# A change to a kernel

A Trainium2 kernel in raw Bass. Each change is traced through the code before it is run; then its result is given, and at the end why.

## The inputs

From the reference program:

~~~python
D_MODEL = 1024
BATCH = 1
SEQ = 512
DEPTH = 1
CONV_CH = 512
CONV_WIDTH = 31
N_HEADS = 8
N_KV_HEADS = 2
HEAD_DIM = 64
WINDOW = 128
ATTN_BLOCK = 128
N_GROUPS = 4
EXPERTS_PER_GROUP = 8
N_EXPERTS = N_GROUPS * EXPERTS_PER_GROUP
EXPERT_TOP_K = 2
D_FF_EXPERT = 512
MOE_BLOCK = 128
NORM_EPS = 1e-6
Q_DIM = N_HEADS * HEAD_DIM
KV_DIM = N_KV_HEADS * HEAD_DIM
IN_COLS = 2 * CONV_CH + Q_DIM + 2 * KV_DIM + 2 * D_MODEL
GDN_HEADS = 4
GDN_HEAD_DIM = 128
GDN_WIDTH = GDN_HEADS * GDN_HEAD_DIM
GDN_CONV = 4
GDN_CHUNK = 64
NSA_HEADS = 8
NSA_KV_GROUPS = 2
NSA_GROUP_HEADS = NSA_HEADS // NSA_KV_GROUPS
NSA_HEAD_DIM = 64
NSA_WIDTH = NSA_HEADS * NSA_HEAD_DIM
NSA_KV_WIDTH = NSA_KV_GROUPS * NSA_HEAD_DIM
CMP_BLOCK = 32
CMP_STRIDE = 16
CMP_HIDDEN = 128
SEL_BLOCK = 64
SEL_COUNT = 16
WINDOW_2 = 512
Q_BLOCK = 128
ROPE_THETA = 500000.0
ROPE_DIM = NSA_HEAD_DIM // 4
FORCED_SCORE = 1000.0
NEG_INF = -1e30
FFN_HIDDEN = -(-8 * D_MODEL // (3 * 256)) * 256
def setup_inputs(seed=0):
    out = dict(first_inputs(seed))
    for name, value in second_inputs(seed + 1).items():
        if name != "x":
            out[name + "_2"] = value
    return out
def setup_inputs(seed=0):
    import zlib
    import numpy as np
    out = dict(_drawn_inputs(seed))
    spreads = {}
    factors = {'g_mix': 3.058,
     'ln_conv_b': 3.007,
     'sinks': 4.038,
     'b_group': 8.911,
     'b_expert': 3.918,
     'mix_norm_gain_2': 4.753,
     'gdn_out_norm_gain_2': 7.884,
     'cmp_pos_k_2': 64.0,
     'cmp_pos_v_2': 64.0,
     'ffn_norm_gain_2': 13.988,
     'b_dw': 3.466}
    for name, (base, spread) in spreads.items():
        noise = np.random.default_rng([zlib.crc32(name.encode()), seed]).standard_normal(out[name].shape)
        drawn = base * np.exp(spread * noise) if base else spread * noise
        out[name] = jnp.asarray(drawn.astype(out[name].dtype))
    for name, factor in factors.items():
        out[name] = (out[name] * factor).astype(out[name].dtype)
    return out
~~~

## The kernel

This version passes the check below. Parts that the changes do not touch are left out, as marked.

~~~python
from contextlib import ExitStack
import concourse.bass as bass
from concourse import mybir
ALU = mybir.AluOpType
ACT = mybir.ActivationFunctionType
F32 = mybir.dt.float32
F32R = mybir.dt.float32r
I32 = mybir.dt.int32
U32 = mybir.dt.uint32
AX_X = mybir.AxisListType.X
P = 128
SEQ, D = 512, 1024
NT = SEQ // P
KD = D // P
# ... lines 15 to 24 left out
    def __init__(self, slabs, tiles, elems=2048):
        self.slabs, self.tiles, self.elems = slabs, tiles, elems
STAGES = {
# ... lines 28 to 34 left out
    _st.first = _s
    _s += _st.slabs
RING = {}
# ... lines 38 to 42 left out
    RING[_name] = _t
    _t += _n
def freed(b, tiles):
    return (tiles + 1 - b) // 2
# ... lines 47 to 56 left out
LEVELS = 6
CHUNK = 64
GH = 4
STEPS = [(i, g, hp, br) for i in range(NT) for g in range(2) for hp in range(2) for br in range(3)]
# ... lines 61 to 96 left out
def each_slab(eng, name, body, peel=0, some=None):
    st = STAGES[name]
    if some != "rest":
        for j in range(min(peel, st.slabs)):
            body(j, (st.first + j) // 2, (st.first + j) % 2)
    if some == "peeled":
        return
    left = st.slabs - peel
    if left // 2 >= 2:
        with eng.Fori(0, left // 2) as i:
            for u in range(peel, peel + 2):
                body(2 * i + u, i + (st.first + u) // 2, (st.first + u) % 2)
    elif left >= 2:
        for j in range(peel, peel + 2 * (left // 2)):
            body(j, (st.first + j) // 2, (st.first + j) % 2)
    if left > 0 and left % 2:
        j = st.slabs - 1
        body(j, (st.first + j) // 2, (st.first + j) % 2)
def program(nc, t):
    with ExitStack() as ctx:
        def sem(name):
            return ctx.enter_context(nc.semaphore(name))
        here = [16512]
        def place(name, shape, dt, at=None):
            n = 4
            for x in shape[1:]:
                n *= x
            if at is None:
                at = here[0]
                here[0] = (at + n + 31) // 32 * 32
            x = nc.alloc_sbuf_tensor_at(name, shape, dt, offset=at)
            place.end = (at + n + 31) // 32 * 32
            return x
# ... lines 130 to 140 left out
        raw = [place(f"raw{i}", [P, 2048], F32) for i in range(2)]
        whi = [place(f"whi{i}", [P, 2048], F32R) for i in range(2)]
        wlo = [place(f"wlo{i}", [P, 2048], F32R) for i in range(2)]
        act_at = here[0]
        acthi = place("acthi", [P, KD, SEQ], F32R)
        actlo = place("actlo", [P, KD, SEQ], F32R)
        a2_at = here[0]
# ... lines 148 to 184 left out
        proj2_at = (229344 - 29 * SEQ * 4) // 32 * 32
        proj2 = place("proj2", [P, 29, SEQ], F32, at=proj2_at)
# ... lines 187 to 192 left out
        def quads(name, at=None):
            return place(name, [P, GH, P], F32, at=at)
        S, Sg, ktok, vb, kbg, kd = [quads(n) for n in ("S", "Sg", "ktok", "vb", "kbg", "kd")]
# ... lines 196 to 226 left out
        blk = [place(f"blk{b}", [P, 16, 62], F32) for b in range(2)]
        assert here[0] <= proj2_at, (here[0], proj2_at)
# ... lines 229 to 236 stand in the diff
        hlo = place("hlo", [P, 22, SEQ], F32R)
        sgb = [place(f"sgb{b}", [P, SEQ], F32) for b in range(2)]
        hv = [place(f"hv{b}", [P, SEQ], F32) for b in range(2)]
        assert here[0] <= 229344
        outT = place("outT", [P, KD, SEQ], F32, at=act_at)
        fscr = place("fscr", [P, NT, D], F32, at=a2_at)
        goutb = place("goutb", [P, D], F32, at=act_at + 16384)
        fin = place("fin", [P, NT, D], F32, at=a2_at + 16384)
# ... lines 245 to 249 left out
        psg = ctx.enter_context(nc.psum_tensor("psg", [P, 2, 512], F32))
# ... lines 251 to 254 left out
        slab_hi = sem("slab_hi")
        slab_lo = sem("slab_lo")
        tile_full = sem("tile_full")
        tile_free = [sem(f"tile_free{i}") for i in range(2)]
# ... lines 259 to 337 left out
        conv2_made = sem("conv2_made")
# ... lines 339 to 349 left out
        merged2_made = sem("merged2_made")
        merged2_hi = sem("merged2_hi")
        merged2_lo = sem("merged2_lo")
# ... lines 353 to 358 left out
        down_used = sem("down_used")
        outT_made = sem("outT_made")
# ... lines 361 to 366 stand in the diff
            return psx[:, USES[tag][1], :]
        def begin(pe, tag):
# ... lines 369 to 398 left out
        def load_slabs(sp, name, peel=0, some=None):
            st = STAGES[name]
            def body(j, half, par):
                if not (isinstance(j, int) and st.first + j < 2):
                    sp.wait_ge(slab_lo, st.first + j - 1)
                srcs, kt = slab_src(name, j)
                dst = raw[par][:, 0:st.elems].rearrange("p (k c) -> p k c", k=kt)
                for h, src in enumerate(srcs):
                    part = dst[:, :, h * P:(h + 1) * P] if name == "gate_up" else dst[:, h * kt // 2:(h + 1) * kt // 2, :]
                    sp.dma_start(part, src).then_inc(slab_loaded[par], 16)
            each_slab(sp, name, body, peel, some)
        def slab_after(name, j):
            if j + 1 < STAGES[name].slabs:
# ... lines 412 to 414 left out
        def split_hi(act, elems, half, par, free):
            act.wait_ge(slab_loaded[par], 32 * half + 32)
# ... lines 417 to 429 stand in the diff
        def half_of(base_tile, per, j):
            return base_tile // 2 + (per // 2) * j
        def next_hi(act, name, j, half, par):
            st = STAGES[name]
            free = RING[name] + st.tiles * j
            if isinstance(j, int):
                nxt = slab_after(name, j)
                if nxt is None:
                    return
                s = STAGES[nxt[0]].first + nxt[1]
                split_hi(act, STAGES[nxt[0]].elems, s // 2, s % 2, 0 if s < 2 else free)
            else:
                split_hi(act, st.elems, half + (1 if par else 0), 1 - par, free)
        def each_slab_act(act, name, body, peel=0):
            st = STAGES[name]
            def both(j, half, par):
                next_hi(act, name, j, half, par)
# ... lines 447 to 458 left out
            for j in range(max(peel, st.slabs - last), st.slabs):
                both(j, (st.first + j) // 2, (st.first + j) % 2)
        def features_by_tokens(pe, name, xhi, xlo, peel=0, after=None):
            st = STAGES[name]
            kt = 4 if st.tiles == 4 else 8
            def body(j, half, par):
                pe.wait_ge(slab_lo, st.first + j + 1)
                wh = whi[par][:, 0:st.elems].rearrange("p (k c) -> p k c", k=kt)
                wl = wlo[par][:, 0:st.elems].rearrange("p (k c) -> p k c", k=kt)
                for f in range(st.tiles):
                    b = (RING[name] + f) % 2
                    pe.wait_ge(tile_free[b], half_of(RING[name] + f, st.tiles, j))
                    c = slice(f * P, (f + 1) * P)
                    for k in range(kt):
                        pe.matmul(psg[:, b, :], wl[:, k, c], xhi[:, k, :], start=(k == 0), stop=False)
                        pe.matmul(psg[:, b, :], wh[:, k, c], xlo[:, k, :], start=False, stop=False)
                        mm = pe.matmul(psg[:, b, :], wh[:, k, c], xhi[:, k, :], start=False, stop=(k == kt - 1))
                    mm.then_inc(tile_full, 1)
# ... lines 477 to 482 stand in the diff
                pe.wait_ge(slab_lo, st.first + j + 1)
                wh = whi[par][:, :].rearrange("p (k c) -> p k c", k=8)
                wl = wlo[par][:, :].rearrange("p (k c) -> p k c", k=8)
                for i in range(NT):
                    b = (RING[name] + i) % 2
                    pe.wait_ge(tile_free[b], half_of(RING[name] + i, st.tiles, j))
                    c = slice(i * P, (i + 1) * P)
                    for k in range(8):
                        pe.matmul(psg[:, b, 0:256], xlo[:, k, c], wh[:, k, :], start=(k == 0), stop=False)
                        pe.matmul(psg[:, b, 0:256], xhi[:, k, c], wl[:, k, :], start=False, stop=False)
                        mm = pe.matmul(psg[:, b, 0:256], xhi[:, k, c], wh[:, k, :], start=False, stop=(k == 7))
                    mm.then_inc(tile_full, 1)
            each_slab(pe, name, body)
# ... lines 496 to 510 left out
        def transposes_of(pe, name, src, made, count):
            pe.wait_ge(made, count)
            for k in range(KD):
# ... lines 514 to 518 left out
                mm.then_inc(tile_full, 1)
        def route(dve, link):
# ... lines 521 to 526 left out
            dve.wait_ge(tile_full, T + 1)
# ... lines 528 to 575 left out
            dve.wait_ge(tile_full, T + 1)
# ... lines 577 to 652 left out
        def block2_pe(pe):
            mm_ = pe.matmul
            transposes_of(pe, "xn2", xn2, xn2_made, NT)
            for b in range(2):
# ... lines 657 to 663 stand in the diff
                mm_(bank(("l2", k)), one[:, :], c4[k % 2][:, :], start=True, stop=True).then_inc(x_full, 1)
            begin(pe, "smalltok")
            pe.wait_ge(rows_made, 3)
            for i in range(NT):
                mm = pe.transpose(bank("smalltok")[:, icols(i)], smallT[:, icols(i)], ident[:, :])
            mm.then_inc(x_full, 1)
            pe.wait_ge(const2_in, 48)
# ... lines 671 to 677 stand in the diff
            features_by_tokens(pe, "nsa_out", act2hi[:, 4:8, :], act2lo[:, 4:8, :])
            pe.wait_ge(merged2_lo, 8)
            tokens_by_features(pe, "out2", acthi, actlo)
            transposes_of(pe, "xnf", xnf, xnf_made, NT)
            for b in range(2):
                pe.wait_ge(tile_free[b], freed(b, RING["xnf"] + 8))
            features_by_tokens(pe, "gate_up", acthi, actlo)
            for b in range(2):
                pe.wait_ge(tile_free[b], freed(b, RING["down"]))
            acc = [psg[:, 0, :], psg[:, 1, :]] + [psx[:, b, :] for b in range(6)]
            first = STAGES["down"].first
            def down_slab(j, par, start=False, stop=False):
                pe.wait_ge(slab_lo, first + j + 1)
                wh = whi[par][:, :].rearrange("p (k c) -> p k c", k=2)
                wl = wlo[par][:, :].rearrange("p (k c) -> p k c", k=2)
                pe.wait_ge(h_lo, 2 * j + 2)
                for kk in range(2):
                    xh = hhi[:, bass.ds(2 * j + kk, 1), :].rearrange("p a c -> p (a c)")
                    xl = hlo[:, bass.ds(2 * j + kk, 1), :].rearrange("p a c -> p (a c)")
                    for d in range(8):
                        c = slice(d * P, (d + 1) * P)
                        pe.matmul(acc[d], wl[:, kk, c], xh, start=start and kk == 0, stop=False)
                        pe.matmul(acc[d], wh[:, kk, c], xl, start=False, stop=False)
                        mm = pe.matmul(acc[d], wh[:, kk, c], xh, start=False, stop=stop and kk == 1)
                mm.then_inc(down_used, 1)
            down_slab(0, first % 2, start=True)
            with pe.Fori(0, 4) as i:
                for u in range(1, 3):
                    down_slab(2 * i + u, (first + u) % 2)
            down_slab(9, (first + 9) % 2)
            down_slab(10, (first + 10) % 2, stop=True)
            pe.wait_ge(outT_made, 8)
            for i in range(NT):
                for h in range(2):
                    T = RING["outT"] + 2 * i + h
                    pe.wait_ge(tile_free[T % 2], T // 2)
# ... lines 714 to 719 stand in the diff
            hb = [slice(h * P, (h + 1) * P) for h in range(GH)]
            begin(pe, ("gc", i))
# ... lines 722 to 725 left out
            for h in range(GH):
                mm = mm_(bank(("beta", i))[:, hb[h]], sel[0:4, h, :], smallT[0:4, c], start=True, stop=True)
# ... lines 728 to 733 stand in the diff
                    mm = pe.transpose(bank(tag)[:, hb[h]], proj2[:, slot0 + h, c], ident[:, :])
                mm.then_inc(x_full, 1)
            begin(pe, ("AT", i))
            read_done(pe, ("beta", i))
            for h in range(GH):
                mm = mm_(bank(("AT", i))[:, hb[h]], proj2[:, 4 + h, c], kbT[:, h, :], start=True, stop=True)
            mm.then_inc(x_full, 1)
            begin(pe, ("QK", i))
            for h in range(GH):
                mm = mm_(bank(("QK", i))[:, hb[h]], proj2[:, 4 + h, c], proj2[:, h, c], start=True, stop=True)
# ... lines 744 to 749 left out
            for l in range(1, LEVELS):
                begin(pe, ("P1", i, l))
                pe.wait_ge(gdn_pool, (LEVELS - 1) * i + l)
                if l == 1:
                    read_done(pe, ("D0", i))
                else:
                    read_done(pe, ("P2", i, l - 1))
# ... lines 757 to 762 stand in the diff
                if l < LEVELS - 1:
                    begin(pe, ("P2", i, l))
                    for h in range(GH):
                        mm = mm_(bank(("P2", i, l))[:, hb[h]], DT[:, h, :], P1s[:, h, :], start=True, stop=True)
                    mm.then_inc(x_full, 1)
                begin(pe, ("P3", i, l))
# ... lines 769 to 774 stand in the diff
            for h in range(GH):
                mm = mm_(bank(("wT", i))[:, hb[h]], kbg[:, h, :], DT[:, h, :], start=True, stop=True)
# ... lines 777 to 781 left out
            for a in range(2):
                r = slice(CHUNK * a, CHUNK * a + CHUNK)
# ... lines 784 to 812 left out
        def nsa_pe(pe):
            mm_ = pe.matmul
            pe.wait_ge(const3_in, 160)
            for k, s_ in enumerate(ROPED):
                begin(pe, ("rope", k))
                mm_(bank(("rope", k)), rotp[:, :], proj2[:, s_, :], start=True, stop=True).then_inc(x_full, 1)
# ... lines 819 to 838 left out
            def scores2(n):
                i, g, hp, br = STEPS[n]
                W = keys_of(br, i)
                for par, tag in enumerate((("sc", n), ("sc2", n))):
                    r = slice(64 * par, 64 * par + 64)
                    begin(pe, tag)
                    k = (kcd, kds, kdw)[br][r, g, 0:W]
                    mm_(bank(tag)[:, 0:W], proj2[r, 17 + 2 * g + hp, icols(i)], k, start=True, stop=True).then_inc(x_full, 1)
# ... lines 847 to 851 left out
            scores2(0)
            scores2(1)
            for n, (i, g, hp, br) in enumerate(STEPS):
                pe.wait_ge(scale_made, n + 1)
                cs = chunks_T(i, br)
                for ci, tiles in enumerate(cs):
                    tag = ("pT", n, ci)
                    begin(pe, tag)
                    for jj, j in enumerate(tiles):
                        for par in range(2):
                            o = slice((2 * jj + par) * P, (2 * jj + par + 1) * P)
                            if br == 0:
                                mm = mm_(bank(tag)[0:31, o], pr[n % 2][:, par, 0:31], scale[n % 2][:, par, :],
                                         start=True, stop=True)
                            else:
# ... lines 867 to 874 stand in the diff
                o = bank(("o", i, g))[0:64, 256 * hp:256 * hp + 256]
                tiles = [0] if br == 0 else range(i + 1)
# ... lines 877 to 884 left out
        def block2_act(act, link):
            A = act.activation
# ... lines 887 to 890 left out
            each_slab_act(act, "small2", lambda j, half, par: None)
            act.wait_ge(tile_full, T + 1)
            A(smallT, psg[:, T % 2, :], ACT.Copy).then_inc(tile_free[T % 2], 1)
            tile_read(act, T)
            A(smallT[0:4, :], smallT[0:4, :], ACT.Sigmoid).then_inc(rows_made, 1)
            A(smallT[64:88, :], smallT[64:88, :], ACT.Sigmoid).then_inc(rows_made, 1)
            a0 = VEC["a_log"][0]
            A(stat[32:36, 141:142], vec[32:36, a0:a0 + 1], ACT.Exp).then_inc(small_act, 1)
            act.wait_ge(small_dve, 1)
# ... lines 900 to 909 stand in the diff
                A(c4[k % 2][:, :], proj2[:, k, :], ACT.Square).then_inc(l2_sq, 1)
                filled(act, ("l2", k))
# ... lines 912 to 917 stand in the diff
                gdn_act_tile(act, i)
            nsa_act(act)
# ... lines 920 to 931 stand in the diff
            upper_tiles(act, "xnf", "ffn_gain", xnf_hi)
            def gated(j, half, par):
                T = RING["gate_up"]
                b = par
                act.wait_ge(tile_full, T + 2 * j + 1)
                if not isinstance(j, int) or j >= 2:
                    act.wait_ge(h_made, j - 1)
                A(sgb[b][:, :], psg[:, T % 2, :], ACT.Silu).then_inc(tile_free[T % 2], 1)
                act.wait_ge(h_made, j + 1)
                A(hhi[:, bass.ds(j, 1), :].rearrange("p a c -> p (a c)"), hv[b][:, :], ACT.Copy).then_inc(h_hi, 1)
            each_slab_act(act, "gate_up", gated, 2)
            first = STAGES["down"].first
            def down_hi(j, used, half, par):
                if used is None:
                    act.wait_ge(tile_full, RING["down"])
                else:
                    act.wait_ge(down_used, used)
                act.wait_ge(slab_loaded[par], 32 * half + 32)
                A(whi[par][:, :], raw[par][:, :], ACT.Copy).then_inc(slab_hi, 1)
# ... lines 951 to 957 left out
            for d in range(4):
                A(outT[:, d, :], acc[d], ACT.Copy).then_inc(outT_made, 1)
            norm_act(act, 5, hres, lambda e: e.wait_ge(x4_made, 1), fscr)
        def upper_tiles(act, name, gain, made):
            for k in range(KD):
                T = RING[name] + k
                act.wait_ge(tile_full, T + 1)
                act.activation(acthi[:, k, :], psg[:, T % 2, :], ACT.Copy, scale=vc(gain, k)).then_inc(made, 1)
        def lower_tiles(dve, name, gain, made):
            for k in range(KD):
                T = RING[name] + k
                dve.wait_ge(made, k + 1)
                dve.scalar_tensor_tensor(out=actlo[:, k, :], in0=psg[:, T % 2, :], scalar=vc(gain, k),
                                         in1=acthi[:, k, :].bitcast(F32), op0=ALU.mult, op1=ALU.subtract)\
                   .then_inc(tile_free[T % 2], 1)
        def evacuate(act, name, dst, slot0, func):
            def body(j, half, par):
                for f in range(2):
                    T = RING[name] + f
                    act.wait_ge(tile_full, T + 2 * j + 1)
# ... lines 978 to 983 stand in the diff
            A(gcb[:, :, :], heads(bank(("gc", i))), ACT.Copy).then_inc(seen(("gc", i)), 1)
            read_done(act, ("gc", i))
            A(egc[:, :, :], gcb[:, :, :], ACT.Exp).then_inc(Q["egc"], 1)
            A(gle, gcb[:, :, CHUNK - 1:P:CHUNK], ACT.Exp).then_inc(Q["gle"], 1)
            filled(act, ("ktok", i))
            A(ktok[:, :, :], heads(bank(("ktok", i))), ACT.Copy).then_inc(seen(("ktok", i)), 1)
            act.wait_ge(Q["dsc_in"], 2 * i + 2)
            A(DSC, DSC, ACT.Exp).then_inc(Q["dsc"], 1)
            act.wait_ge(Q["dec_in"], 4 * i + 4)
            A(decS[:, :, :], decS[:, :, :], ACT.Exp).then_inc(Q["dec"], 1)
            filled(act, ("D0", i))
            A(Dm[:, :, :], heads(bank(("D0", i))), ACT.Copy).then_inc(seen(("D0", i)), 1)
# ... lines 996 to 1001 stand in the diff
            A(u_[:, :, :], heads(bank(("u", i))), ACT.Copy).then_inc(seen(("u", i)), 1)
            filled(act, ("O", i))
            act.wait_ge(Q["S"], 2 * i + 3)
            for h in range(GH):
                A(Sg[:, h, :], bank(("O", i))[:, h * P:(h + 1) * P], ACT.Square,
                  accum_out=SS2[:, h:h + 1]).then_inc(Q["sq"], 1)
            act.wait_ge(Q["var"], i + 1)
            A(SD2, VAR2, ACT.Sqrt).then_inc(Q["sd"], 1)
        def nsa_act(act):
            A = act.activation
            for tag, dst in (("vslc", vtS), ("vwin", vtW)):
                filled(act, tag)
                A(dst[:, :, :], heads(bank(tag)), ACT.Copy).then_inc(seen(tag), 1)
            for b, tag in enumerate(("hidk", "hidv")):
                filled(act, tag)
                A(hid[:, b, :], bank(tag)[:, 0:62], ACT.Silu).then_inc(seen(tag), 1)
            filled(act, "kc")
            A(kcd[:, :, :], bank("kc")[:, 0:62].rearrange("p (g n) -> p g n", n=31), ACT.Copy, scale=0.125)\
                .then_inc(seen("kc"), 1)
            filled(act, "vc")
            A(vct[0:31, :, :], bank("vc")[0:31, 0:128].rearrange("p (g d) -> p g d", d=64), ACT.Copy)\
                .then_inc(seen("vc"), 1)
            def exps(n):
                i, g, hp, br = STEPS[n]
                W = keys_of(br, i)
                b = n % 2
                act.wait_ge(sm_max, n + 1)
# ... lines 1029 to 1034 stand in the diff
                for ci, tiles in enumerate(chunks_T(i, br)):
                    tag = ("pT", n, ci)
                    filled(act, tag)
                    if br == 0:
                        A(prT[n % 2][0:31, 0, :, :], bank(tag)[0:31, 0:256].rearrange("p (a c) -> p a c", c=P), ACT.Copy)\
                            .then_inc(seen(tag), 1)
                    else:
                        m = len(tiles)
                        A(prT[n % 2][:, tiles[0]:tiles[0] + m, :, :],
                          bank(tag)[:, 0:256 * m].rearrange("p (j a c) -> p j a c", a=2, c=P), ACT.Copy)\
# ... lines 1045 to 1050 stand in the diff
            dve.wait_ge(norm_rs, 3)
            dve.wait_ge(gf_in, 16)
            for i in range(NT):
# ... lines 1054 to 1062 left out
            r = slice(32, 36)
# ... lines 1064 to 1071 left out
            for f in range(12):
# ... lines 1073 to 1075 left out
                if f:
                    dve.wait_ge(conv2_made, 4 * f)
                TS(y, x, w[3], None, ALU.mult).then_inc(conv2_made, 1)
                for s_ in range(1, 4):
                    dve.wait_ge(conv2_made, 4 * f + s_)
                    STT(out=y[:, s_:SEQ], in0=x[:, 0:SEQ - s_], scalar=w[3 - s_], in1=y[:, s_:SEQ], op0=ALU.mult,
                        op1=ALU.add).then_inc(conv2_made, 1)
            for k in range(8):
                read_done(dve, ("l2", k))
                link(dve.reciprocal(l2r[k % 2][:, :], l2r[k % 2][:, :]))
                STT(out=proj2[:, k, :], in0=proj2[:, k, :], scalar=(128.0 ** -0.5 if k < 4 else 1.0),
# ... lines 1087 to 1095 left out
                gdn_dve_tile(dve, link, i)
            nsa_dve_(dve, link)
            dve.wait_ge(branch_hi, 1)
# ... lines 1099 to 1118 stand in the diff
            dve.sem_inc(x3_made, 1)
            norm_dve(dve, 4)
            dve.wait_ge(norm_rs, 5)
# ... lines 1122 to 1124 left out
            def hidden(j, half, par):
                T = RING["gate_up"]
                b = par
                dve.wait_ge(tile_full, T + 2 * j + 2)
# ... lines 1129 to 1131 left out
                TT(hv[b][:, :], psg[:, 1 - T % 2, :], sgb[b][:, :], ALU.mult).then_inc(h_made, 1)
# ... lines 1133 to 1135 left out
                TT(hlo[:, bass.ds(j, 1), :].rearrange("p a c -> p (a c)"), hv[b][:, :],
                   hhi[:, bass.ds(j, 1), :].rearrange("p a c -> p (a c)").bitcast(F32), ALU.subtract).then_inc(h_lo, 1)
# ... lines 1138 to 1142 left out
            for i in range(NT):
                for h in range(2):
                    T = RING["outT"] + 2 * i + h
                    dve.wait_ge(tile_full, T + 1)
                    dst = hres[:, i, 512 * h:512 * h + 512]
                    TT(dst, dst, psg[:, T % 2, :], ALU.add).then_inc(tile_free[T % 2], 1)
            for b in range(2):
                dve.wait_ge(tile_free[b], freed(b, RING["outT"] + 8))
# ... lines 1151 to 1157 left out
        def add_product(dve, name):
            def body(j, half, par):
                for i in range(NT):
                    T = RING[name] + i
                    dve.wait_ge(tile_full, T + 4 * j + 1)
                    dst = hres[:, i, bass.ds(256 * j, 256)]
                    dve.tensor_tensor(dst, dst, psg[:, T % 2, 0:256], ALU.add).then_inc(tile_free[T % 2], 1)
            each_slab(dve, name, body)
        def gdn_dve_tile(dve, link, i):
# ... lines 1167 to 1170 left out
            TT(kbT[:, :, :], proj2[:, 4:8, c], heads(bank(("beta", i))), ALU.mult).then_inc(seen(("beta", i)), 1)
            read_done(dve, ("gc", i))
            for a in range(2):
                r = slice(CHUNK * a, CHUNK * a + CHUNK)
                TT(DSC[r, :], gcb[r, :, CHUNK * a + CHUNK - 1], gct[r, :], ALU.subtract).then_inc(Q["dsc_in"], 1)
            for h in range(GH):
                TS(decS[:, h, :], gcb[:, h, :], gct[:, h:h + 1], 0.0, ALU.subtract, ALU.min).then_inc(Q["dec_in"], 1)
            dve.wait_ge(Q["egc"], i + 1)
            TT(qgT[:, :, :], proj2[:, 0:4, c], egc[:, :, :], ALU.mult).then_inc(Q["qgT"], 1)
# ... lines 1180 to 1203 left out
            for l in range(1, LEVELS):
                if l < LEVELS - 1:
                    filled(dve, ("P2", i, l))
                    TT(Dm[:, :, :], Dm[:, :, :], heads(bank(("P2", i, l))), ALU.subtract).then_inc(seen(("P2", i, l)), 1)
                    read_done(dve, ("P2", i, l))
                filled(dve, ("P3", i, l))
                TT(DT[:, :, :], DT[:, :, :], heads(bank(("P3", i, l))), ALU.subtract).then_inc(seen(("P3", i, l)), 1)
# ... lines 1211 to 1225 left out
                dve.sem_inc(Q["S"], 1)
# ... lines 1227 to 1238 left out
        def nsa_dve_(dve, link):
# ... lines 1240 to 1252 left out
            for b, s_ in enumerate((21, 22)):
                for g in range(2):
                    for par in range(2):
                        for m in range(2):
                            src = proj2[64 * g:64 * g + 64, s_, :].rearrange("p (n r two) -> p two r n", r=8, two=2)
                            pos = posT[64 * par:64 * par + 64, b, 8 * m:8 * m + 8].unsqueeze(2).to_broadcast([64, 8, 31])
                            dst = blk[b][64 * par:64 * par + 64, 8 * m:8 * m + 8, 31 * g:31 * g + 31]
                            if par == g:
                                TT(dst, src[:, par, :, m:m + 31], pos, ALU.add).then_inc(Q2["blk"], 1)
                            else:
                                link(TS(dst, src[:, par, :, m:m + 31], 1.0, None, ALU.mult))
                                TT(dst, dst, pos, ALU.add).then_inc(Q2["blk"], 1)
# ... lines 1265 to 1310 left out
        def _(sp):
            sp.dma_start(hres[:, :, :], t["x"].rearrange("(i p) d -> p i d", p=P)).then_inc(x_in, 16)
            for dst, src in ((vec, t["vec"]), (ident, t["ident"]), (relneg, t["relneg"]), (tri, t["tri"]),
                             (desc, t["desc"])):
                sp.dma_start(dst[:, :], src).then_inc(const_in, 16)
# ... lines 1316 to 1395 left out
            for dst, src in ((gmask[:, :, :], t["gmask"]), (sel[:, :, :], t["sel"])):
                sp.dma_start(dst, src).then_inc(const2_in, 16)
# ... lines 1398 to 1417 left out
        def _(pool):
# ... lines 1419 to 1423 left out
            split_lo(pool, "in1", 2)
            split_lo(pool, "gates1")
            split_lo(pool, "attn_out")
            split_lo(pool, "conv_out")
            split_lo(pool, "out1")
            split_lo(pool, "small2")
# ... lines 1430 to 1435 left out
            pool.wait_ge(over_done, 1)
            for c in range(2 * NT):
                pool.indirect_dma_start(out=yg[c][:, :], out_offset=None, in_=ys_dram,
# ... lines 1439 to 1445 stand in the diff
                        pool.wait_ge(gdn_at, i + 1)
# ... lines 1447 to 1452 stand in the diff
        def _(act):
            steps = [0]
            def link(ins):
                steps[0] += 1
                ins.then_inc(act_step, 1)
                act.wait_ge(act_step, steps[0])
            norm_act(act, 0, hres, lambda e: e.wait_ge(x_in, 16), xn)
            act.wait_ge(const_in, 128)
            for k in range(KD):
                act.wait_ge(tile_full, RING["xn1"] + k + 1)
                act.activation(acthi[:, k, :], psg[:, k % 2, :], ACT.Copy, scale=vc("g_mix", k)).then_inc(hi_made, 1)
            split_hi(act, 2048, 0, 0, 0)
            def copy_tiles(j, half, par):
                for f in range(2):
                    T = RING["in1"] + f
                    act.wait_ge(tile_full, T + 2 * j + 1)
                    act.activation(proj[:, 2 * j + f, :], psg[:, T % 2, :], ACT.Sigmoid if 2 <= j < 4 else ACT.Copy)\
# ... lines 1470 to 1480 left out
            def unit_probsT(u):
# ... lines 1482 to 1485 left out
                act.activation(pT[u % 2][:, 0:W // P, :], psx[:, 2:2 + W // P, :], ACT.Copy).then_inc(probsT_copied, 1)
            def gates_and_unit(j, half, par):
                for f in range(2):
                    T = RING["gates1"] + 2 * j + f
                    act.wait_ge(tile_full, T + 1)
                    act.activation(proj[:, 14 + 2 * j + f, :], psg[:, T % 2, :], ACT.Copy).then_inc(tile_free[T % 2], 1)
# ... lines 1492 to 1500 left out
            for b in range(2):
                act.wait_ge(tile_free[b], freed(b, RING["attn_out"]))
            act.activation(proj[:, 22:30, :], proj[:, 22:30, :], ACT.Sigmoid).then_inc(gates_sig, 1)
            act.wait_ge(heads_copied, 16)
            act.activation(acthi[:, 4:8, :], attnT[:, :, :], ACT.Copy).then_inc(attn_hi, 1)
# ... lines 1506 to 1508 left out
            act.activation(proj[:, 14:22, :], proj[:, 14:22, :], ACT.Sigmoid).then_inc(gates_sig, 1)
# ... lines 1510 to 1517 left out
            act.activation(acthi[:, 0:4, :], proj[:, 0:4, :], ACT.Copy).then_inc(conv_split, 1)
            next_hi(act, "attn_out", 1, *slab_place("attn_out", 1))
            def merged_upper(j, half, par):
                for f in range(4):
                    act.wait_ge(merged_made, 4 * j + f + 1)
                    act.activation(act2hi[:, 4 * j + f, :], proj[:, 14 + 4 * j + f, :], ACT.Copy).then_inc(merged_hi, 1)
# ... lines 1524 to 1526 left out
            for k in range(0, KD, 2):
                T = RING["xnffn"] + k
                act.wait_ge(tile_full, T + 1)
                act.activation(xtT[:, k, :], psg[:, T % 2, :], ACT.Copy).then_inc(tile_free[T % 2], 1)
            T = RING["router"]
            act.wait_ge(tile_full, T + 1)
# ... lines 1533 to 1538 left out
            def expert_act(e, b, stored, sems, full_gu, full_y, store=True):
                s_gu, s_sg, s_hmT_full, s_hmT, s_y, s_yo = sems
                act.wait_ge(s_gu, e + 1)
                act.activation(sg[64:128, :], psx[0:64, full_gu, :], ACT.Silu).then_inc(s_sg, 1)
# ... lines 1543 to 1548 left out
                act.activation(yo[b][:, :], psx[:, full_y, :], ACT.Copy).then_inc(s_yo, 1)
# ... lines 1550 to 1566 left out
        def _(pe):
# ... lines 1568 to 1606 left out
            def attention_steps(j, f):
                if f == 0:
                    if j == 0:
                        for b in range(2):
                            pe.wait_ge(tile_free[b], freed(b, RING["gates1"]))
# ... lines 1612 to 1643 left out
            for b in range(2):
                pe.wait_ge(tile_free[b], freed(b, T))
            for k in range(KD):
                mm = pe.matmul(psg[0:36, T % 2, :], wr[:, k, :], xtT[:, k, :], start=(k == 0), stop=(k == KD - 1))
            mm.then_inc(tile_full, 1)
            T = RING["router_t"]
            pe.wait_ge(tile_free[1 - T % 2], freed(1 - T % 2, T))
            for i in range(NT):
                mm = pe.transpose(psg[:, T % 2, 36 * i:36 * i + 36], rt[0:36, i, :], ident[0:36, 0:36])
            mm.then_inc(tile_full, 1)
# ... lines 1654 to 1657 left out
            pe.matmul(psg[:, T % 2, 128:256], one[:, :], rt[:, 11, :], start=True, stop=True).then_inc(tile_full, 1)
# ... lines 1659 to 1685 left out
            def expert_pe(e, b, half, last=False, first=False):
# ... lines 1687 to 1692 left out
                pe.wait_ge(wd_in[b], 16 * half + 16)
# ... lines 1694 to 1718 left out
        def _(dve):
            steps = [0]
            def link(ins):
                steps[0] += 1
                ins.then_inc(dve_step, 1)
                dve.wait_ge(dve_step, steps[0])
# ... lines 1725 to 1736 left out
            for b in range(2):
                dve.wait_ge(tile_free[b], freed(b, RING["in1"] + 8))
# ... lines 1739 to 1754 left out
            for b in range(2):
                dve.wait_ge(tile_free[b], freed(b, RING["gates1"]))
# ... lines 1757 to 1812 left out
            def gated_attention(fs):
                for f in fs:
                    T = RING["attn_out"] + f
                    dve.wait_ge(tile_full, T + 1)
# ... lines 1817 to 1834 left out
            for b in range(2):
                dve.wait_ge(tile_free[b], freed(b, RING["attn_out"] + 8))
            dve.wait_ge(gates_sig, 2)
            for f in range(8):
                T = RING["conv_out"] + f
                dve.wait_ge(tile_full, T + 1)
# ... lines 1841 to 1848 left out
            def add_residual(j, half, par):
                for i in range(NT):
                    T = RING["out1"] + i
                    dve.wait_ge(tile_full, T + 4 * j + 1)
                    dst = hres[:, i, bass.ds(256 * j, 256)]
                    dve.tensor_tensor(dst, dst, psg[:, T % 2, 0:256], ALU.add).then_inc(tile_free[T % 2], 1)
            each_slab(dve, "out1", add_residual)
            dve.wait_ge(tile_free[0], freed(0, RING["out1"] + 16))
            dve.wait_ge(tile_free[1], freed(1, RING["out1"] + 16))
# ... lines 1858 to 1864 left out
            for k in range(1, KD, 2):
                T = RING["xnffn"] + k
                dve.wait_ge(tile_full, T + 1)
                dve.tensor_copy(xtT[:, k, :], psg[:, T % 2, :]).then_inc(tile_free[T % 2], 1)
# ... lines 1869 to 1902 left out
def host_arrays(i):
# ... lines 1904 to 1934 left out
    half = 8
# ... lines 1936 to 1982 left out
~~~

## The check

Each version is built for the chip and then run in the instruction-level simulator with its race detector on. The run must end, and the outputs must be finite and agree with the reference within bounds. A version can fail by a data race, a semaphore race, a deadlock, NaN or inf, wrong values, a read of memory that it has not written, or a refusal by the build. The simulator fills memory that was never written with NaN and refuses most reads of bytes that still belong to an earlier tile. The race detector takes semaphore waits and drains, with what follows from them, as order. Queue order serves between TensorE's matmuls and transposes, except in the row-tile case below; on another engine it does not order a compute instruction's write after an earlier compute instruction's read, whatever the distance. It also counts as data races, when nothing orders them, two engines on one PSUM bank and 32-partition quadrant, reads included; two matmuls from different row tiles of one tiling mode into one bank and quadrant; and two Pool instructions in which different Q7 cores both read or both write the same 16 partitions, the cores being counted from each operand's start partition. A wait on an engine's compute instruction covers its earlier compute instructions. Most reads of SBUF or PSUM bytes last written under another tensor's name are refused, padding included.

## Change 1, to the kernel above

~~~diff
--- before.py
+++ after.py
@@ -229,8 +229,6 @@
         pr = [place(f"pr{b}", [P, 2, SEQ], F32, at=w1_at + 4096 * b) for b in range(2)]
         scale = [place(f"scale{b}", [P, 2, P], F32, at=w1_at + 16384 + 1024 * b) for b in range(2)]
         prT = [place(f"prT{b}", [P, 4, 2, P], F32, at=w1_at + 8192 + 4096 * b) for b in range(2)]
-        mg = place("mg", [P, 16, SEQ], F32, at=a2_at + 32768)
-        assert a2_at + 32768 + 32768 <= proj2_at + 8 * 2048, (a2_at, proj2_at)
         xnf = place("xnf", [P, NT, D], F32, at=a2_at)
         here[0] = a2_at
         hhi = place("hhi", [P, 22, SEQ], F32R)
@@ -361,6 +359,8 @@
         x4_made = sem("x4_made")
         gout_in = sem("gout_in")
         out_made = sem("out_made")
+        values_made = sem("values_made")
+        gates2_made = sem("gates2_made")
         out_stored = sem("out_stored")
         SLOPES = [2.0 ** -(h + 1) for h in range(8)]
         def bank(tag):
@@ -417,13 +417,13 @@
             if not (isinstance(free, int) and free == 0):
                 act.wait_ge(tile_full, free)
             act.activation(whi[par][:, 0:elems], raw[par][:, 0:elems], ACT.Copy).then_inc(slab_hi, 1)
-        def split_lo(pool, name, peel=0):
+        def split_slab_lo(pool, name, j, par):
             st = STAGES[name]
-            def body(j, half, par):
-                pool.wait_ge(slab_hi, st.first + j + 1)
-                pool.tensor_tensor(wlo[par][:, 0:st.elems], raw[par][:, 0:st.elems],
-                                   whi[par][:, 0:st.elems].bitcast(F32), ALU.subtract).then_inc(slab_lo, 1)
-            each_slab(pool, name, body, peel)
+            pool.wait_ge(slab_hi, st.first + j + 1)
+            pool.tensor_tensor(wlo[par][:, 0:st.elems], raw[par][:, 0:st.elems],
+                               whi[par][:, 0:st.elems].bitcast(F32), ALU.subtract).then_inc(slab_lo, 1)
+        def split_lo(pool, name, peel=0, some=None):
+            each_slab(pool, name, lambda j, half, par: split_slab_lo(pool, name, j, par), peel, some)
         def slab_place(name, j):
             n = STAGES[name].first + j
             return n // 2, n % 2
@@ -477,6 +477,30 @@
                     if after is not None:
                         after(j, f)
             each_slab(pe, name, body, peel if after is None else st.slabs)
+        def product_part(pe, name, n, xhi, xlo):
+            tile, quarter = n // 4, n % 4
+            T, j = RING[name] + tile, tile // 2
+            par = slab_place(name, j)[1]
+            if quarter == 0:
+                pe.wait_ge(slab_lo, STAGES[name].first + j + 1)
+                pe.wait_ge(tile_free[T % 2], T // 2)
+            wh = whi[par][:, :].rearrange("p (k c) -> p k c", k=8)
+            wl = wlo[par][:, :].rearrange("p (k c) -> p k c", k=8)
+            c = slice(tile % 2 * P, (tile % 2 + 1) * P)
+            for k in (2 * quarter, 2 * quarter + 1):
+                pe.matmul(psg[:, T % 2, :], wl[:, k, c], xhi[:, k, :], start=(k == 0), stop=False)
+                pe.matmul(psg[:, T % 2, :], wh[:, k, c], xlo[:, k, :], start=False, stop=False)
+                mm = pe.matmul(psg[:, T % 2, :], wh[:, k, c], xhi[:, k, :], start=False, stop=(k == 7))
+            if quarter == 3:
+                mm.then_inc(tile_full, 1)
+        def part_out(act, name, n, dst):
+            if n % 4 == 3:
+                tile = n // 4
+                T = RING[name] + tile
+                act.wait_ge(tile_full, T + 1)
+                act.activation(proj2[:, dst(tile), :], psg[:, T % 2, :], ACT.Copy).then_inc(tile_free[T % 2], 1)
+                if tile % 2 and tile // 2 + 1 < STAGES[name].slabs:
+                    next_hi(act, name, tile // 2 + 1, *slab_place(name, tile // 2 + 1))
         def tokens_by_features(pe, name, xhi, xlo):
             st = STAGES[name]
             def body(j, half, par):
@@ -657,7 +681,8 @@
                 pe.wait_ge(tile_free[b], freed(b, RING["xn2"] + 8))
             features_by_tokens(pe, "small2", acthi, actlo)
             features_by_tokens(pe, "in2q", acthi, actlo)
-            features_by_tokens(pe, "in2n", acthi, actlo)
+            for n in range(8):
+                product_part(pe, "in2n", n, acthi, actlo)
             for k in range(8):
                 begin(pe, ("l2", k))
                 pe.wait_ge(l2_sq, k + 1)
@@ -671,7 +696,6 @@
             for i in range(NT):
                 gdn_pe(pe, i)
             nsa_pe(pe)
-            features_by_tokens(pe, "in2m", acthi, actlo)
             pe.wait_ge(branch_lo, 1)
             features_by_tokens(pe, "gdn_out", act2hi, act2lo)
             pe.wait_ge(branch_lo, 2)
@@ -714,6 +738,14 @@
                     for d in range(4):
                         mm = pe.transpose(psg[:, T % 2, d * P:(d + 1) * P], outT[:, 4 * h + d, icols(i)], ident[:, :])
                     mm.then_inc(tile_full, 1)
+        def gdn_part(i, l):
+            return 8 + 8 * i + 2 * (l - 1)
+        def nsa_parts(n):
+            return range(n + (n + 2) // 3, n + 1 + (n + 3) // 3)
+        def gate_slot(f):
+            return f if f < 8 else (f + 4 if f < 13 else f + 8)
+        def gates2(f):
+            return proj2[:, gate_slot(f), :]
         def gdn_pe(pe, i):
             mm_ = pe.matmul
             c = icols(i)
@@ -728,6 +760,7 @@
             mm.then_inc(x_full, 1)
             if i == 0:
                 pe.wait_ge(l2_made, 8)
+                pe.wait_ge(values_made, 1)
             for tag, slot0 in ((("ktok", i), 4), (("vtok", i), 8)):
                 begin(pe, tag)
                 for h in range(GH):
@@ -757,6 +790,8 @@
                 for h in range(GH):
                     mm = mm_(bank(("P1", i, l))[:, hb[h]], AL[l % 2][:, h, :], Dm[:, h, :], start=True, stop=True)
                 mm.then_inc(x_full, 1)
+                if l < LEVELS - 1:
+                    product_part(pe, "in2n", gdn_part(i, l), acthi, actlo)
                 read_done(pe, ("P1", i, l))
                 if l > 1:
                     read_done(pe, ("P3", i, l - 1))
@@ -769,6 +804,8 @@
                 for h in range(GH):
                     mm = mm_(bank(("P3", i, l))[:, hb[h]], P1s[:, h, :], DT[:, h, :], start=True, stop=True)
                 mm.then_inc(x_full, 1)
+                if l < LEVELS - 1:
+                    product_part(pe, "in2n", gdn_part(i, l) + 1, acthi, actlo)
             begin(pe, ("wT", i))
             read_done(pe, ("P3", i, LEVELS - 1))
             pe.wait_ge(Q["scaled"], 3 * i + 3)
@@ -867,8 +904,11 @@
                                 mm = mm_(bank(tag)[:, o], pr[n % 2][:, par, icols(j)], scale[n % 2][:, par, :],
                                          start=True, stop=True)
                     mm.then_inc(x_full, 1)
-                    if ci == 0 and n + 2 < len(STEPS):
-                        scores2(n + 2)
+                    if ci == 0:
+                        if n + 2 < len(STEPS):
+                            scores2(n + 2)
+                        for part in nsa_parts(n):
+                            product_part(pe, "in2m", part, acthi, actlo)
                 read_done(pe, ("pT", n, len(cs) - 1))
                 if hp == 0 and br == 0:
                     begin(pe, ("o", i, g))
@@ -900,10 +940,11 @@
             link(A(rowt[1][32:36, :], rowt[1][32:36, :], ACT.Exp, scale=-1.0))
             A(rowt[1][32:36, :], rowt[1][32:36, :], ACT.Ln, bias=one[32:36, 0:1]).then_inc(small_act, 1)
             evacuate(act, "in2q", proj2, 1, ACT.Copy)
-            evacuate(act, "in2n", proj2, 17, ACT.Copy)
-            act.wait_ge(conv2_made, 48)
-            link(A(proj2[:, 0:12, :], proj2[:, 0:12, :], ACT.Silu))
-            link(A(proj2[:, 13:17, :], proj2[:, 13:17, :], ACT.Silu))
+            act.wait_ge(conv2_made, 32)
+            link(A(proj2[:, 0:8, :], proj2[:, 0:8, :], ACT.Silu))
+            next_hi(act, "in2n", 0, *slab_place("in2n", 0))
+            for n in range(8):
+                part_out(act, "in2n", n, attention_slot)
             for k in range(8):
                 if k >= 2:
                     filled(act, ("l2", k - 2))
@@ -912,6 +953,11 @@
                 if k >= 2:
                     act.wait_ge(l2_made, k - 1)
                 A(l2r[k % 2][:, :], bank(("l2", k)), ACT.Sqrt, bias=stat[:, 140:141]).then_inc(seen(("l2", k)), 1)
+            act.wait_ge(conv2_made, 48)
+            for b in range(2):
+                act.wait_ge(tile_free[b], freed(b, RING["in2n"]))
+            A(proj2[:, 8:12, :], proj2[:, 8:12, :], ACT.Silu).then_inc(values_made, 1)
+            A(proj2[:, 13:17, :], proj2[:, 13:17, :], ACT.Silu).then_inc(values_made, 1)
             read_done(act, "smalltok")
             A(EGCT.rearrange("p (i h) -> p i h", h=4), smalltok[:, :, 32:36], ACT.Exp).then_inc(small_act, 1)
             for i in range(NT):
@@ -920,12 +966,15 @@
             act.wait_ge(nsa_done, 1)
             A(act2hi[:, 0:4, :], proj2[:, 8:12, :], ACT.Copy).then_inc(branch_hi, 1)
             A(act2hi[:, 4:8, :], proj2[:, 17:21, :], ACT.Copy).then_inc(branch_hi, 1)
-            evacuate(act, "in2m", mg, 0, ACT.Sigmoid)
+            for b in range(2):
+                act.wait_ge(tile_free[b], freed(b, RING["gdn_out"]))
+            for a, b in ((0, 8), (12, 17), (21, 24)):
+                A(proj2[:, a:b, :], proj2[:, a:b, :], ACT.Sigmoid).then_inc(gates2_made, 1)
             each_slab_act(act, "gdn_out", lambda j, half, par: None)
             def merged_upper(j, half, par):
                 for f in range(4):
                     act.wait_ge(merged2_made, 4 * j + f + 1)
-                    A(acthi[:, 4 * j + f, :], mg[:, 4 * j + f, :], ACT.Copy).then_inc(merged2_hi, 1)
+                    A(acthi[:, 4 * j + f, :], gates2(4 * j + f), ACT.Copy).then_inc(merged2_hi, 1)
             each_slab_act(act, "nsa_out", merged_upper)
             each_slab_act(act, "out2", lambda j, half, par: None)
             norm_act(act, 4, hres, lambda e: e.wait_ge(x3_made, 1), xnf)
@@ -978,6 +1027,8 @@
                     act.activation(dst[:, bass.ds(slot0 + 2 * j + f, 1), :].rearrange("p a c -> p (a c)"),
                                    psg[:, T % 2, :], func).then_inc(tile_free[T % 2], 1)
             each_slab_act(act, name, body)
+        def attention_slot(f):
+            return 17 + f
         def gdn_act_tile(act, i):
             A = act.activation
             filled(act, ("gc", i))
@@ -996,6 +1047,9 @@
             for l in range(1, LEVELS):
                 filled(act, ("P1", i, l))
                 A(P1s[:, :, :], heads(bank(("P1", i, l))), ACT.Copy).then_inc(seen(("P1", i, l)), 1)
+                if l > 1:
+                    for n in range(2):
+                        part_out(act, "in2n", gdn_part(i, l - 1) + n, attention_slot)
             filled(act, ("wT", i))
             A(nwT[:, :, :], heads(bank(("wT", i))), ACT.Copy, scale=-1.0).then_inc(seen(("wT", i)), 1)
             filled(act, ("u", i))
@@ -1029,6 +1083,7 @@
                 for par, tag in enumerate((("sc", n), ("sc2", n))):
                     A(pr[b][:, par, 0:W], bank(tag)[:, 0:W], ACT.Exp, bias=stat[:, 220 + 2 * b + par:221 + 2 * b + par],
                       accum_out=stat[:, 224 + 2 * b + par:225 + 2 * b + par]).then_inc(seen(tag), 1)
+            next_hi(act, "in2m", 0, *slab_place("in2m", 0))
             exps(0)
             exps(1)
             for n, (i, g, hp, br) in enumerate(STEPS):
@@ -1045,6 +1100,11 @@
                             .then_inc(seen(tag), 1)
                 if n + 2 < len(STEPS):
                     exps(n + 2)
+                if n > 0:
+                    for part in nsa_parts(n - 1):
+                        part_out(act, "in2m", part, gate_slot)
+            for part in nsa_parts(len(STEPS) - 1):
+                part_out(act, "in2m", part, gate_slot)
         def block2_dve(dve, link):
             TT, TS, STT = dve.tensor_tensor, dve.tensor_scalar, dve.scalar_tensor_tensor
             norm_dve(dve, 2)
@@ -1099,20 +1159,19 @@
             TT(act2lo[:, 0:4, :], proj2[:, 8:12, :], act2hi[:, 0:4, :].bitcast(F32), ALU.subtract).then_inc(branch_lo, 1)
             dve.wait_ge(branch_hi, 2)
             TT(act2lo[:, 4:8, :], proj2[:, 17:21, :], act2hi[:, 4:8, :].bitcast(F32), ALU.subtract).then_inc(branch_lo, 1)
-            for b in range(2):
-                dve.wait_ge(tile_free[b], freed(b, RING["gdn_out"]))
+            dve.wait_ge(gates2_made, 3)
             for f in range(8):
                 T = RING["gdn_out"] + f
                 dve.wait_ge(tile_full, T + 1)
-                TT(mg[:, f, :], psg[:, T % 2, :], mg[:, f, :], ALU.mult).then_inc(tile_free[T % 2], 1)
+                TT(gates2(f), psg[:, T % 2, :], gates2(f), ALU.mult).then_inc(tile_free[T % 2], 1)
             for f in range(8):
                 T = RING["nsa_out"] + f
                 dve.wait_ge(tile_full, T + 1)
-                TT(mg[:, 8 + f, :], psg[:, T % 2, :], mg[:, 8 + f, :], ALU.mult).then_inc(tile_free[T % 2], 1)
+                TT(gates2(8 + f), psg[:, T % 2, :], gates2(8 + f), ALU.mult).then_inc(tile_free[T % 2], 1)
                 tile_read(dve, T)
-                TT(mg[:, f, :], mg[:, f, :], mg[:, 8 + f, :], ALU.add).then_inc(merged2_made, 1)
+                TT(gates2(f), gates2(f), gates2(8 + f), ALU.add).then_inc(merged2_made, 1)
                 dve.wait_ge(merged2_hi, f + 1)
-                TT(actlo[:, f, :], mg[:, f, :], acthi[:, f, :].bitcast(F32), ALU.subtract).then_inc(merged2_lo, 1)
+                TT(actlo[:, f, :], gates2(f), acthi[:, f, :].bitcast(F32), ALU.subtract).then_inc(merged2_lo, 1)
             add_product(dve, "out2")
             for b in range(2):
                 dve.wait_ge(tile_free[b], freed(b, RING["out2"] + 16))
@@ -1439,7 +1498,7 @@
                                         in_offset=bass.IndirectOffsetOnAxis(ap=idx[:, 8 + c:9 + c], axis=0))\
                     .then_inc(rows_gathered[c], 16)
             split_lo(pool, "in2q")
-            split_lo(pool, "in2n")
+            split_lo(pool, "in2n", 3, "peeled")
             for i in range(NT):
                 for l in range(1, LEVELS):
                     if l == 1:
@@ -1447,6 +1506,8 @@
                     if l > 2:
                         filled(pool, ("P1", i, l - 2))
                     pool.tensor_tensor(AL[l % 2][:, :, :], AT[:, :, :], gm(2 + l), ALU.mult).then_inc(gdn_pool, 1)
+                if i < 2:
+                    split_slab_lo(pool, "in2n", 3 + i, slab_place("in2n", 3 + i)[1])
             for name in ("in2m", "gdn_out", "nsa_out", "out2", "gate_up", "down"):
                 split_lo(pool, name)
         @block.scalar
~~~

### Trace

1. The hunks, in order.
 - `mg` (16 × 512 F32 at `a2_at + 32768`) and its assert go.
 - Semaphores `values_made` and `gates2_made` come.
 - `split_lo` is divided into `split_slab_lo` plus a loop with `some`.
 - `product_part` (PE) and `part_out` (ACT) are new: a quarter of a tile's 24 matmuls into `psg[:, T % 2, :]`, and its evacuation to `proj2`.
 - PE: in2n becomes eight parts before `l2`; the in2m call after `nsa_pe` goes.
 - Index helpers `gdn_part`, `nsa_parts`, `gate_slot`, `gates2` come.
 - `gdn_pe`: a wait on `values_made`, and two parts for each l below 5. `nsa_pe`: `nsa_parts(n)` at each step.
 - ACT: Silu is split into 0:8, 8:12 and 13:17; in2m's sigmoid is done in `proj2` after NSA; `merged_upper` reads `gates2`. `gdn_act_tile` and `nsa_act` gain `part_out`.
 - DVE: `mg` becomes `gates2`.
 - Pool: three in2n slabs early, slabs 3 and 4 after GDN tiles 0 and 1.

2. Do the parts cover each stage? In2n: 8 early, then `8 + 8 * i + 2 * (l - 1)`: i=0, l=1 gives 8, 9; i=1, l=1 gives 16; i=3, l=4 gives 38, 39. That is 40 parts, 10 tiles, 5 slabs. NSA widths give 512 + 6·128 = 1280 columns, 10 tiles, and Pool's 3 + 2 slabs agree. In2m: n=0 gives range(0,2), n=1 gives 2, n=2 gives 3, n=3 gives 4, 5; n=47 gives range(63,64). That is 64 parts, 16 tiles, as `mg` had.

3. Is one accumulation kept whole across quarters? Quarter 0 starts with `start=(k == 0)`, quarter 3 ends with `stop=(k == 7)`. The matmuls between them go to `bank(...)` in `psx`. While in2n and in2m run, `psg` is used by the tile ring only, and tiles alternate banks. The Trainium skill's PSUM page says `first_mm` clears only its own bank's bits, so the open sum survives.

4. Bank reuse: `pe.wait_ge(tile_free[T % 2], T // 2)`. Of the tiles before T, T // 2 have T's parity, for even and odd T alike. ACT's `tile_full, T + 1` precedes its read. No bank meets two engines.

5. Slab pipeline for in2n. `next_hi(act, "in2n", 0)` splits slab 1, slab 0 having been split by in2q's last step. After tile 1, `next_hi(1)` splits slab 2; after tile 3, slab 3; after tile 5, slab 4; after tile 7, in2m slab 0; after tile 9, `5 < 5` is false. Each split waits for `tile_full` at `RING + 2j`, so the old contents of that `whi` parity have been used. In2m goes likewise: `next_hi(0)` in `nsa_act` splits slab 1, and the one after tile 13 splits gdn_out slab 0.

6. Can Pool and ACT wait for each other in GDN? Tile 3 is parts 12 to 15, i=0, l=3 and 4; ACT frees it at l=5, after `filled(("P1", 0, 5))`, and then splits slab 3. Pool's five `AL` products for i=0 precede its wait for that slab, so P1 at l=5 can run. PE first needs slab 3 at part 24, i=2, l=1. Slab 4 comes in the same way at i=1 and is needed at part 32, i=3. The peeled slab 2 needs only tile 1, before GDN. No cycle.

7. NSA progress. PE at step n issues pT, then `scores2(n + 2)`, then its parts. ACT at step n does `exps(n + 2)` and then the parts of n − 1. A tile starting at part 4t needs tile t − 2, finished at part 4t − 5, some three or more steps back; ACT's step there needs pT products and scores already issued. Slab j+1 is split after tile 2j − 1 and needed at tile 2j + 2. Closed.

8. SP's order lies in left-out lines. In2m slab 0 formerly loaded before GDN, since the old in2n evacuation split it there; now its load waits for in2n slab 3's lower half, made inside GDN. Would anything GDN needs be queued behind it? Two of the three `const2` loads are at the printed `sel` lines, ahead of the left-out tail; whether any slab load of in2m stands earlier is not shown, and no printed line puts one there.

9. Silu order. `conv2_made` 32 means f = 0 to 7 are done at four increments each. From step 1's slots, the raw values start at slot 1 and the convolution for f reads slot f + 1 and writes slot f, on the evidence of `evacuate(..., 1, ...)` and the 0:12 Silu. So convolutions 8 to 11 touch slots 8 to 12, and Silu on 0:8 is free of them. Silu on 8:12 waits for 48. Silu on 13:17 reads ACT's own evacuation; the `tile_free` waits up to `RING["in2n"]` order that. PE's v transposes come after `values_made` 1. DVE's use of slots 13 to 16 comes after later ACT increments (`Q["sd"]`), which cover the earlier instruction.

10. Who orders NSA's reads of slots 17 to 26, now written during GDN? The last write, tile 9, is at ACT i=3, l=5, before `nwT`, `u_` and `Q["sd"]`. DVE's output tile needs `Q["sd"]`, and PE's scan must have `nwT`; its waits are in left-out lines that the diff does not change. Both cover tile 9, so `rope` and `blk` read settled data.

11. Do gate writes in NSA destroy live slots? Gates go to 0–7, 12–16 and 21–23. Slots 0–7 are last read by GDN tile 3, on PE and DVE. ACT's first gate write follows `sm_max` from DVE, whose NSA work follows GDN's, and `tile_full` from PE. That covers slots 13–16 also. Slots 21 and 22 feed `blk`, and 23 a rope, all ahead of the first scores; tile 13, slot 21, starts at part 52, about n=38. GDN output (8–11) and NSA queries and output (17–20) are left alone. Whether a left-out NSA buffer overlays those slots is not shown.

12. Are in2m's inputs alive? `acthi` and `actlo` had to last until after NSA before, too. Their next writers, `merged_upper` and DVE's `actlo`, come after gdn_out and nsa_out tiles, which PE issues after all parts.

13. Sigmoid and merge. ACT waits for `tile_free` up to `RING["gdn_out"]`, covering its own gate writes, then makes 3 increments over 8 + 5 + 3 = 16 slots. DVE waits for 3. Its `act2lo` reads 8:12 and 17:21, disjoint. `tile_read(dve, T)` still precedes the add, and `merged2_made` and `merged2_hi` keep their counts. `nsa_out` merges 8 tiles, 4 to a slab, so two slabs: j is a Python integer and `f < 8` is decidable.

14. Legality: ACT and DVE use PSUM with F32, Pool touches SBUF only, the largest ACT span (8 × 512) is below the old 12 × 512. Space shrinks.

15. No printed line yields a fault. The riskiest accesses are the gate writes over `proj2` in NSA, closed by `act.wait_ge(sm_max, n + 1)` with `tile_full`. The remaining doubt is SP's hidden load order and hidden overlays. A pass is forecast.

Verdict before the run: it passes the check (chance of passing: 80 in 100).

### Result

The version passed the check.

## Why change 1 passed

A near version failed with a data race:

~~~text
RaceCondition: Single-core race (core 0)
READ(proj2_112) without proper synchronization with prior op WRITE(proj2_112) which is Activation instruction #659, but this READ is only synchronized with Activation instructions through #658.
Prior Instruction I-2241 : ACT Activation wait:S[tile_full]>=132 out=[dt.float32@proj2_112_set+11776:[[14848, 128], [1, 512]]] in=[dt.float32@psg_set+512:[[1024, 128], [1, 512]], 0, 1, 0] func=ActivationFunctionType.Copy  update:S[tile_free1]++1
[cut]
~~~

From that version to this one:

~~~diff
--- before.py
+++ after.py
@@ -967,4 +967,6 @@
             A(act2hi[:, 0:4, :], proj2[:, 8:12, :], ACT.Copy).then_inc(branch_hi, 1)
             A(act2hi[:, 4:8, :], proj2[:, 17:21, :], ACT.Copy).then_inc(branch_hi, 1)
+            for b in range(2):
+                act.wait_ge(tile_free[b], freed(b, RING["gdn_out"]))
             for a, b in ((0, 8), (12, 17), (21, 24)):
                 A(proj2[:, a:b, :], proj2[:, a:b, :], ACT.Sigmoid).then_inc(gates2_made, 1)
~~~

The place where the near version broke is the in-place sigmoid on ScalarE: `A(proj2[:, a:b, :], proj2[:, a:b, :], ACT.Sigmoid)` reads gates that the same engine's `part_out` copied. The check takes semaphore waits and drains as order, not queue order on ScalarE.

The near version lacked `act.wait_ge(tile_free[b], freed(b, RING["gdn_out"]))`. Its message names an ACT Copy that waits for `tile_full` 132 and writes at element 11776, which is 23 × 512, so slot 23. `gate_slot(15)` is 23: this is the last in2m tile, T = 131, evacuated by the last `part_out` loop of `nsa_act`. The reading instruction is cut from the message; it is likely the sigmoid over (21, 24). It was synchronized through #658, one short of #659, so the wait on `nsa_done` did not cover that last copy.

With in2m's 16 tiles ending at T = 131, and `RING["gdn_out"]` taken as the next number, 132, `freed(1, 132)` is 66. Tiles 1, 3, … 131 are 66, so the wait includes that copy's increment of `tile_free1`. The rule comes from the check and the message. The Trainium skill's Vector engine page also warns of stale same-engine reads, with a ScalarE accumulator case; this pair was not run on a chip.

The trace in hindsight. The forecast was right. Step 13 decided it: it names the two waits and says they cover ACT's own gate writes.

Step 10, "slots 17 to 26, now written during GDN": the first eight parts put slots 17 and 18 in place before GDN; only 19 to 26 are written during it. Step 11, "about n=38": `nsa_parts(39)` is range(52, 54), so part 52 falls at n = 39. Step 7's order on PE holds for a step's first chunk only: `if ci == 0` puts a later chunk's pT after the parts.

Step 8 rested on SP's left-out load order, step 9 on inferred slots, step 10 on left-out scan waits, step 11 on unseen overlays. The result settles load order and overlays in the simulator. Step 15 named other accesses as riskiest; the near version broke on the sigmoid's read.

To carry over. When a gate's activation is moved off the PSUM evacuation into a later in-place pass on the same ScalarE queue, check that a semaphore wait or an explicit drain covers the very last evacuation before that pass reads it.
